# A change to a kernel

A Trainium2 kernel in raw Bass. Each change is traced through the code before it is run; then its result is given, and at the end why.

## The inputs

From the reference program:

~~~python
D_MODEL = 1024
BATCH = 1
SEQ = 256
DEPTH = 2
MEM_LEN = 256
HEAD_DIM = 64
SELF_WIDTH = 3 * D_MODEL // 4
N_MOBA_HEADS = SELF_WIDTH // HEAD_DIM
N_DIFF_HEADS = SELF_WIDTH // (2 * HEAD_DIM)
N_MEM_HEADS = 4
MEM_WIDTH = N_MEM_HEADS * HEAD_DIM
A_IN = 3 * SELF_WIDTH + MEM_WIDTH
B_IN = SELF_WIDTH + MEM_WIDTH
D_FF = 4 * D_MODEL
MOBA_BLOCK = 256
MOBA_TOPK = 3
Q_BLOCK = 128
MOBA_Q_CHUNK = 32
ROPE_THETA = 10000.0
EPS = 1e-6
NEG = -1e30
N_A_LAYERS = DEPTH // 2
N_B_LAYERS = DEPTH - N_A_LAYERS
DEPTH_2 = 1
CHUNK = 64
MIX_WIDTH = D_MODEL
A_WIDTH = MIX_WIDTH // 2
B_WIDTH = MIX_WIDTH - A_WIDTH
A_HEADS = A_WIDTH // HEAD_DIM
B_HEADS = B_WIDTH // HEAD_DIM
KV_LATENT = 128
IDX_HEADS = 4
IDX_DIM = 32
TOPK_MAX = 256
NUM_BUCKETS = 32
MAX_DISTANCE = 128
ROPE_BASE = 10000.0
RMS_EPS = 1e-6
GN_EPS = 1e-5
FFN_HIDDEN = ((-(-(8 * D_MODEL) // 3) + 255) // 256) * 256
IN_WIDTH = sum(IN_SIZES)
IN_OFFSETS = [int(o) for o in np.cumsum(IN_SIZES)[:-1]]
def setup_inputs(seed=0):
    out = dict(first_inputs(seed))
    for name, value in second_inputs(seed + 1).items():
        if name != "x":
            out[name + "_2"] = value
    return out
def setup_inputs(seed=0):
    import zlib
    import numpy as np
    out = dict(_drawn_inputs(seed))
    spreads = {}
    factors = {'a_lambda': 3.282,
     'a_mem_norm': 8.0,
     'kv_norm': 4.868,
     'b_norm_attn': 8.0,
     'b_mem_norm': 8.0,
     'q_norm_w_2': 8.0,
     'k_norm_w_2': 8.0,
     'kv_norm_w_2': 6.984,
     'rel_bias_2': 5.981,
     'ret_gn_w_2': 7.887,
     'ret_gn_b_2': 6.938,
     'norm2_w_2': 4.229}
    for name, (base, spread) in spreads.items():
        noise = np.random.default_rng([zlib.crc32(name.encode()), seed]).standard_normal(out[name].shape)
        drawn = base * np.exp(spread * noise) if base else spread * noise
        out[name] = __import__('jax').numpy.asarray(drawn.astype(out[name].dtype))
    for name, factor in factors.items():
        out[name] = (out[name] * factor).astype(out[name].dtype)
    return out
~~~

## The kernel

This version passes the check below. Parts that the changes do not touch are left out, as marked.

~~~python
from contextlib import ExitStack
import math
import numpy as np
import concourse.bass as bass
from concourse import mybir
F32 = mybir.dt.float32
F32R = mybir.dt.float32r
BF16 = mybir.dt.bfloat16
ACT = mybir.ActivationFunctionType
ALU = mybir.AluOpType
AX_X = mybir.AxisListType.X
P = 128
TOK = 256
NT = TOK // P
D = 1024
KT = D // P
DH = 64
COLS = 512
# ... lines 19 to 24 left out
CHUNKS = DFF // COLS
# ... lines 26 to 42 left out
SMALL = 292
# ... lines 44 to 46 left out
def shape_tables():
    half = DH // 2
    pos = np.arange(TOK, dtype=np.float32)[:, None]
# ... lines 50 to 64 left out
    t = np.arange(TOK, dtype=np.float64)[:, None]
# ... lines 66 to 69 left out
def build(nc, A, out):
# ... lines 71 to 89 left out
    STEPS = []
    count = Step()
    count.t, count.hi, count.chunk, count.s, count.o, count.item, count.resid = 0, 0, 0, 0, 0, 0, 0
    count.rstd, count.rope, count.exp, count.relu2, count.osq, count.ss = 0, 0, 0, 0, 0, 0
    count.decayed, count.w, count.dots = 0, 0, 0
    free = {}
    def add(kind):
        st = Step()
        st.kind = kind
        STEPS.append(st)
        return st
    ctx = ExitStack()
    with ctx:
# ... lines 103 to 106 left out
        raw = sb("raw", [P, RING, UK * COLS])
        whi = sb("whi", [P, RING, UK * COLS], F32R)
        wlo = sb("wlo", [P, RING, UK * COLS], F32R)
        x = sb("x", [P, NT, D])
        set_hi = [sb(f"set{i}_hi", [P, KT, TOK], F32R) for i in range(2)]
        set_lo = [sb(f"set{i}_lo", [P, KT, TOK], F32R) for i in range(2)]
        o_nat = sb("o_nat", [P, NT, D])
        zq = sb("zq", [P, 2, NT, COLS])
        rt = sb("rope_tmp", [P, 2, COLS])
        qk = sb("qk", [P, 24, TOK])
        v = sb("v", [P, NT, SELF])
        e = sb("e", [P, 2, COLS])
        wT = sb("wT", [P, 2, COLS])
        memkv = sb("memkv", [P, 2, COLS])
# ... lines 121 to 133 left out
        selmask = sb("selmask", [P, NT, TOK], BF16)
        stat = sb("stat", [P, STATS])
        newton = sb("newton", [P, 2, 16])
        minus_half = sb("minus_half", [P, 16])
        junk1 = sb("junk1", [P, P], BF16)
        rel8 = sb("rel8", [32, 8])
        mem_nat = o_nat
        hidden = zq[:, 0, :, :]
# ... lines 142 to 153 stand in the diff
        onehot = e[0:32, 0, :]
        biasvec = e[0:8, 1, :]
        grow = [qk[0:len(group) * KT, 23 - i, 0:P] for i, group in enumerate((GAINS[:FIRST], GAINS[FIRST:]))]
        headq = qk[:, 0:16, :].rearrange("p (b c) n -> p b c n", c=2)
        ncol = [0]
        def col(n):
            ncol[0] += n
            assert ncol[0] <= STATS, ncol
            return stat[:, ncol[0] - n:ncol[0]]
        pb = lambda n: ctx.enter_context(nc.psum_tensor(n, [P, COLS], F32))
        Pb = [pb(f"proj{i}") for i in range(2)]
        Tb = [pb(f"turn{i}") for i in range(2)]
        Sb = [pb(f"score{i}") for i in range(2)]
# ... lines 167 to 173 left out
        mul_done = sem("mul_done")
# ... lines 175 to 177 left out
        chunk_evac = sem("chunk_evac")
# ... lines 179 to 199 left out
        qsq_done = sem("qsq_done")
        decayed = sem("decayed")
        yc_done = sem("yc_done")
        ysq_done = sem("ysq_done")
# ... lines 204 to 240 left out
        def multiply(u, lhs, k0, use, bank, start, stop, hold=False, tiles=range(NT)):
            st = add("multiply")
            st.u, st.lhs, st.k0, st.use, st.bank, st.start = u, lhs, k0, use, bank, start
            st.stop, st.freed, st.tiles = stop, [free[bank, t] for t in range(NT)] if start else None, tiles
# ... lines 245 to 251 left out
        def half_around(action, us, h, lhs, use, bank="P"):
            done = multiply_around(action, us[h], lhs, UK * h, use, bank, h == 0, h == 1)
            split(us[h] + AHEAD)
            return done
        def evacuate(u, pieces, scale, slot_free=None, silu=False, bank="P"):
            st = add("evacuate")
            st.u, st.pieces, st.scale, st.chunk = u, pieces, scale, count.chunk
            st.slot_free, st.silu, st.bank = slot_free, silu, bank
            for t in range(NT):
                free[bank, t] = (chunk_evac, 2 * count.chunk + t + 1)
            count.chunk += 1
            return st
        def rope(slot, n, table):
            st = add("rope")
            st.slot, st.n, st.table, st.chunk, st.rope = slot, n, table, count.chunk, count.rope
# ... lines 267 to 293 left out
        def scores(kind, pair, t, q, k, need):
            it = Step()
            it.kind, it.pair, it.t, it.q, it.k, it.need = kind, pair, t, q, k, need
            it.n, it.buf, it.i, it.nm = P * (t + 1), len(ITEMS) % 2, len(ITEMS), col(2)
            it.rs, it.before = col(2), ITEMS[-2] if len(ITEMS) > 1 else None
            if kind == "mem":
                it.n = TOK
            if kind == "diff":
                both = (col(2), col(2)) if t == 0 else ITEMS[-1].both
# ... lines 303 to 331 left out
        def residual(half, bank, u, scale):
            st = add("residual")
            st.half, st.bank, st.u, st.scale, st.r = half, bank, u, scale, count.resid
            count.resid += 2
            for t in range(NT):
                free[bank, t] = (resid_done, st.r + t + 1)
            return st
        def statistics(src, ready, factor=None, kind="plain"):
            st = add("statistics")
            st.src, st.ready, st.n, st.ss, st.rs = src, ready, count.rstd, col(2), col(2)
            st.what, st.factor = kind, factor
            if kind == "final":
                st.ss2, st.r2 = col(2), col(2)
            st.sums = count.ss
            count.ss += 2 if kind == "final" else 1
# ... lines 347 to 360 left out
        def out_units(w, rows=(0, 512)):
            return [unit(w, r, [(c, COLS)]) for r in rows for c in (0, COLS)]
        def mul_chunk_half(us, h, lhs, uses, bank="P", mixed=()):
# ... lines 364 to 386 left out
        ev = evacuate(memA[1], mem_pieces(0), rs_mem)
# ... lines 388 to 403 left out
        ev = evacuate(vm[1], [((0, 256), lambda t: v[:, t, 512:768]), ((256, 512), lambda t: zq[:, 0, t, 0:256])],
# ... lines 405 to 411 left out
        multiply(v0[0], 0, 0, x1[0], "P", True, False, hold=True, tiles=[0])
# ... lines 413 to 415 left out
        multiply(v0[0], 0, 0, x1[0], "P", True, False, hold=True, tiles=[1])
# ... lines 417 to 421 left out
        ev = evacuate(v0[1], [((0, 512), lambda t: v[:, t, 0:512])], rs_x)
# ... lines 423 to 444 left out
            multiply(memB[h], 1, UK * h, mB[h], "P", h == 0, h == 1, hold=True, tiles=[t])
# ... lines 446 to 465 left out
        ev = evacuate(memB[1], mem_pieces(1), rs_mem, slot_free=zfree[1])
# ... lines 467 to 495 left out
        def memory_keys():
            return turn_heads(zq[:, 1], [0, 1], mem_keys, chunk_ready(memB_chunk))[-1]
# ... lines 498 to 500 left out
        def mlp_units(w_up, w_down):
            base = len(UNITS)
            up = lambda j: [unit(w_up, h * UK * P, [(j * COLS, COLS)]) for h in range(2)]
            down = lambda j: [unit(w_down, j * COLS, [(c * COLS, COLS)]) for c in range(2)]
# ... lines 505 to 530 left out
        def mlp_end(base, gain, scale):
# ... lines 532 to 535 left out
            r0 = residual(0, "S", ul, scale)
# ... lines 537 to 540 left out
            return a, residual(1, "O", ul + 1, scale), ul + 1
        sc, base = mlp(A["a_w_up"][0], A["a_w_down"][0], 1, uses_a, r, g_at("a_norm_mlp"))
        a0, r1, last = mlp_end(base, g_at("b_norm_attn"), sc)
# ... lines 544 to 555 left out
        evacuate(q1[1], [((0, 512), lambda t: zq[:, 1, t, :])], rs_b, slot_free=zfree[1])
        r1_ = rope(1, 256, rope1)
        turn_kv = lambda h: turn_operand(x, h, [(g_at("kv_norm"), 0, UK * h)], (resid_done, r1.r + 2), 2 * last + 2)[-1]
        xk = [half_around(lambda: turn_kv(h), q0, h, 1, xb[h], "O") for h in range(2)]
        evacuate(q0[1], [((0, 512), lambda t: zq[:, 0, t, :])], rs_b, slot_free=zfree[0], bank="O")
        r0_ = rope(0, 512, rope1)
        qm_use = half_around(lambda: turn_heads(zq[:, 1], [0, 1, 2, 3], heads(0, 4, 4), rope_ready(r1_.rope))[-1],
# ... lines 563 to 566 left out
        evacuate(k0[1], [((0, 512), lambda t: zq[:, 1, t, :])], rs_b, slot_free=zfree[1])
# ... lines 568 to 570 left out
        q_use = turn_heads(zq[:, 0], [0, 1, 2, 3], heads(0, 0, 4), rope_ready(r0_.rope))[-1]
        zfree[0] = q_use + 1
        memV = (chunk_evac, 2 * memB_chunk + 2)
        mul_chunk_half(kv1, 0, 0, xk, mixed=(m[2], m[3]))
        attend(m[0], memV); attend(m[1], memV); turn_weights(m[2]); turn_weights(m[3])
        k_use = turn_heads(zq[:, 1], [0, 1, 2, 3], pairs(0, 16, 4), rope_ready(r2_.rope))[-1]
# ... lines 577 to 582 left out
        ev = evacuate(kv1[1], [((0, 256), lambda t: zq[:, 0, t, 0:256]), ((256, 512), lambda t: v[:, t, 0:256])],
                      rs_b, slot_free=zfree[0])
        v_first = (chunk_evac, 2 * ev.chunk + 2)
# ... lines 586 to 589 left out
        k2_use = turn_heads(zq[:, 0], [0, 1], pairs(0, 20, 2), rope_ready(r3_.rope))[-1]
# ... lines 591 to 594 left out
        ev = evacuate(v1[1], [((0, 512), lambda t: v[:, t, 256:768])], rs_b)
        v_all = (chunk_evac, 2 * ev.chunk + 2)
# ... lines 597 to 607 left out
        st = add("late_loads")
        st.o, st.e = count.o, ITEMS[-1].exp + 1
        sc, base = mlp(A["b_w_up"][0], A["b_w_down"][0], 0, uses_a, r, g_at("b_norm_mlp"))
        a0, r1, last = mlp_end(base, g_at("norm1_w_2"), sc)
        w = A["w_in_2"][0]
        sm = [unit(w, h * UK * P, [(512, SMALL)]) for h in range(2)]
        at = 512 + SMALL
        kb, qb, vb, qa, gb = (chunk_units(w, [(c, COLS)]) for c in (at + COLS, at, at + 2 * COLS, 0, at + 3 * COLS))
# ... lines 616 to 619 left out
        add("bias_load").u = last
# ... lines 621 to 623 left out
        ev = evacuate(sm[1], [((0, SMALL), lambda t: zs[:, t, :])], rs_2)
        small = add("small_norm")
        small.chunk, small.ss, small.rs = ev.chunk, col(2), col(2)
        mul_chunk_half(kb, 1, 0, xb, "S")
        evacuate(kb[1], [((0, 512), lambda t: zq[:, 1, t, :])], rs_2, slot_free=zfree[1], bank="S")
# ... lines 629 to 637 left out
        evacuate(qb[1], [((0, 512), lambda t: zq[:, 0, t, :])], rs_2, slot_free=zfree[0], bank="O")
        rq = rope(0, 512, rope2)
        def index_scores(t):
            n = P * (t + 1)
            per = COLS // n
            st = add("index_scores")
            st.t, st.n, st.per, st.use, st.banks, st.dots = t, n, per, sn_use, [], count.dots
            st.m8, st.ind = col(8), col(4)
            for b in range(4 // per):
                count.dots += 1
                st.banks.append(s_use((dots_done, count.dots)))
            return st
        def retention_scores(p, after):
            st = add("retention_scores")
            st.p, st.use, st.banks, st.after = p, max(kb_use, qb_use), [], after
            for a in range(2):
                count.decayed += 1
                st.banks.append(s_use((decayed, count.decayed)))
        def retention_out(p):
            st = add("retention_out")
            st.p, st.need = p, vr_need
            st.o, st.o_free = o_use()
            return o_full, st.o + 1
        def idx_item(p, t):
            return scores("idx", p, t, p, qk[:, Q_KA, :], max(ka_use, qa_use))
        def select(ix, first, last):
            st = add("select")
            st.st, st.rounds = ix, (first, last)
# ... lines 666 to 668 left out
            multiply(us[h], 0, UK * h, use[h], "P", h == 0, h == 1, hold=True, tiles=[t])
# ... lines 670 to 672 left out
        kava.use, kava.s, kava.ss, kava.rs = sn_use, s_use((kava_done, 1)), col(2), col(2)
# ... lines 674 to 678 left out
        i1 = index_scores(1)
        kb_use = turn_heads(zq[:, 1], [0, 1, 2, 3], heads(0, 4, 4), rope_ready(rk.rope))[-1]
        zfree[1] = kb_use + 1
        step("index_sum", i1)
        tile(vb, 1, 0, xb)
        select(i0, 0, 4)
# ... lines 685 to 687 left out
        ev = evacuate(vb[1], [((0, 512), lambda t: v[:, t, 0:512])], rs_2)
        vr_need = (chunk_evac, 2 * ev.chunk + 2)
        qb_use = turn_heads(zq[:, 0], [0, 1, 2, 3], pairs(0, Q_QB, 4), rope_ready(rq.rope))[-1]
# ... lines 691 to 693 left out
        r = retention_out(0)
        retention_scores(1, r)
        select(i0, 4, 8)
        tile(qa, 0, 1, xb)
        split(qa[0] + AHEAD)
        r = retention_out(1)
        retention_scores(2, r)
        ka_use = turn_heads(sn[:, :, 0, :].rearrange("p t n -> p t n"), [0], pairs(0, Q_KA, 1),
                            lambda t: (ka_done, t + 1))[-1]
# ... lines 703 to 718 stand in the diff
        split(gb[0] + AHEAD)
        tile(gb, 1, 0, xb)
        qa_use = turn_heads(zq[:, 0], [0, 1, 2, 3], heads(0, 0, 4), lambda t: (qn_done, t + 1))[-1]
        zfree[0] = qa_use + 1
        st = add("gain_load")
        st.free = zfree[0]
        step("group_scale", group)
        tile(gb, 1, 1, xb)
# ... lines 727 to 729 left out
        evacuate(gb[1], [((0, 512), lambda t: zq[:, 1, t, :])], rs_2, slot_free=zfree[1], silu=True)
        group.gate = (chunk_evac, 2 * count.chunk)
        turn_weights(d[0]); turn_weights(d[1])
        d += [idx_item(2, 0), idx_item(3, 0)]
        step("group_gate", group)
# ... lines 735 to 737 left out
        o2 = turn_operand(o_nat, 1, [(None, 1, UK)], (ob_done, 2), 0)[-1]
# ... lines 739 to 741 left out
        multiply(ua, 1, UK, o2, "P", True, False, hold=True, tiles=[0])
# ... lines 743 to 745 left out
        multiply(ua, 1, UK, o2, "P", True, False, hold=True, tiles=[1])
        mix(d[6]); mix(d[7]); turn_weights(d[6]); turn_weights(d[7])
        split(ua + AHEAD)
        multiply(ub, 1, UK, o2, "S", True, False, hold=True, tiles=[0])
        attend(d[6], va_need)
        o_a = attend(d[7], va_need)
        o1 = turn_operand(o_nat, 0, [(None, 1, 0)], (o_evac, o_a), 0)[-1]
        multiply(ub, 1, UK, o2, "S", True, False, hold=True, tiles=[1])
# ... lines 754 to 779 left out
        st = add("ffn")
        st.base, st.uset, st.hset, st.t0, st.hi0 = fbase, 1, 0, count.t, count.hi
        st.relu0, st.rs = count.relu2, rs_f
        st.freed = {b: [free[b, t] for t in range(NT)] for b in "PSO"}
        st = add("store")
        st.u, st.rs, st.r = len(UNITS) - 1, rs_f, count.resid
# ... lines 786 to 802 left out
        def _(sp):
# ... lines 804 to 810 left out
            def load_mlp(base, w_up, w_down):
                with sp.Fori(0, CHUNKS - 1) as j:
                    for c in range(4):
# ... lines 814 to 817 left out
                        for i in range(2):
                            if c < 2:
                                rows = (c * UK + 2 * i) * P
                                src = w_up[rows:rows + 2 * P, bass.ds(j * COLS + COLS, COLS)]
                            else:
                                src = w_down[bass.ds(j * COLS + 2 * i * P, 2 * P), (c - 2) * COLS:(c - 1) * COLS]
# ... lines 824 to 841 left out
            def load_gains(group):
                names = (GAINS[:FIRST], GAINS[FIRST:])[group]
                for i, g in enumerate(names):
                    g_ap = A[g] if len(A[g].shape) == 1 else A[g][0]
                    sp.dma_start(grow[group][i * KT:(i + 1) * KT, :], g_ap.rearrange("(k p) -> k p", p=P))\
                      .then_inc(gains_landed[group], 16)
            def load_constants():
# ... lines 849 to 852 left out
                sp.dma_start(rt[:, 0, 0:256], A["a_lambda"][0].rearrange("a d -> (a d)").partition_broadcast(P))\
# ... lines 854 to 865 left out
            def load_memory(h):
                cols = slice(h * COLS, (h + 1) * COLS)
# ... lines 868 to 887 left out
            last = STEPS[-1]
            for i, (half, t) in enumerate((c, t) for c in range(2) for t in range(NT)):
                sp.wait_ge(resid_done, last.r + i + 1)
                sp.dma_start(out_rows[:, t, half * COLS:(half + 1) * COLS], x[:, t, half * COLS:(half + 1) * COLS])\
# ... lines 892 to 894 left out
        def _(pool):
# ... lines 896 to 900 left out
            def inverse_rms(dst, ss, n, eps=EPS):
                width = dst.shape[1]
                var, r2 = newton[:, 0, 0:width], newton[:, 1, 0:width]
                behind(pool.tensor_scalar(var, ss, 1.0 / n, eps, ALU.mult, ALU.add))
# ... lines 905 to 910 left out
            def inverse_of_sums(dst, ss, n, eps=EPS):
                sums[0] += 1
                pool.wait_ge(sum_done, sums[0])
                inverse_rms(dst, ss, n, eps).then_inc(inverse_done, 1)
            def do_rope(st):
                nh = st.n // DH
                for t in range(NT):
                    pool.wait_ge(chunk_evac, 2 * (st.chunk - 1) + t + 1)
                    if st.rope or t:
                        pool.wait_ge(rope_done, 2 * st.rope + t)
                    z = zq[:, st.slot, t, 0:st.n].rearrange("p (h d) -> p h d", d=DH)
                    zh = zq[:, st.slot, t, 0:st.n].rearrange("p (h x d) -> p h x d", x=2, d=DH // 2)
                    t1 = rt[:, 0, 0:st.n].rearrange("p (h d) -> p h d", d=DH)
                    t2 = rt[:, 1, 0:st.n].rearrange("p (h x d) -> p h x d", x=2, d=DH // 2)
                    cos = st.table[:, t, 0:64].unsqueeze(1).broadcast_to([P, nh, DH])
                    pool.tensor_tensor(t1, z, cos, ALU.mult)
                    for i in range(2):
                        sin = st.table[:, t, 64 + 32 * i:96 + 32 * i].unsqueeze(1).broadcast_to([P, nh, DH // 2])
                        last = pool.tensor_tensor(t2[:, :, i, :], zh[:, :, 1 - i, :], sin, ALU.mult)
                    behind(last)
                    pool.tensor_tensor(zq[:, st.slot, t, 0:st.n], rt[:, 0, 0:st.n], rt[:, 1, 0:st.n], ALU.add)\
                        .then_inc(rope_done, 1)
            for st in STEPS:
# ... lines 934 to 958 left out
                elif st.kind == "statistics":
                    pool.wait_ge(ss_done, st.sums + 1)
                    ins = inverse_rms(st.rs, st.ss, D)
                    if st.what == "square":
                        behind(ins)
                        ins = pool.tensor_tensor(st.rs, st.rs, st.rs, ALU.mult)
                    ins.then_inc(rstd_done, 1)
                    if st.what == "final":
                        pool.wait_ge(ss_done, st.sums + 2)
                        behind(inverse_rms(st.r2, st.ss2, D))
                        pool.tensor_tensor(st.rs, st.rs, st.r2, ALU.mult).then_inc(rstd_done, 1)
                elif st.kind == "diff_norm":
                    pool.wait_ge(osq_done, st.items[1].osq)
                    inverse_rms(st.ors, st.oss, P).then_inc(inverse_done, 1)
                elif st.kind == "late_loads":
# ... lines 974 to 1002 stand in the diff
            def split_hi(u):
                if u >= N_UNITS:
                    return
                act.wait_ge(landed[slot[u]], 32 * fills[u])
                if prev[u] is not None:
                    act.wait_ge(mul_done, 2 * prev[u] + 2)
                act.activation(shaped(whi, u), shaped(raw, u), ACT.Copy).then_inc(hi_done, 1)
            def split_hi_loop(u, j, j0, per):
# ... lines 1011 to 1013 left out
            def mlp_chunk(st, j, peel, last=False):
# ... lines 1015 to 1021 left out
                if last:
                    hidden_hi(st, j + 1, 0, 2)
                one(u0 + 3)
            def relu(multiplied, bank=Pb):
                for t in range(NT):
                    act.wait_ge(mul_done, multiplied + (t + 1))
                    act.activation(hidden[:, t, :], bank[t][:], ACT.Relu).then_inc(relu_done, 1)
# ... lines 1029 to 1036 left out
            def hidden_hi(st, j, k0, per):
                for b in range(2):
                    act.wait_ge(t_full, j * 2 + (st.t0 + b + 1))
                    k = k0 + per * b
                    act.activation(set_hi[st.uset][:, k:k + per, :], Tb[(st.t0 + b) % 2][:, 0:per * TOK], ACT.Copy)\
                       .then_inc(t_hi, 1)
            def silu(st, multiplied, bank=Pb):
                for t in range(NT):
                    act.wait_ge(mul_done, multiplied + (t + 1))
                    act.activation(zq[:, 1, t, 0:FCHUNK], bank[t][:, 0:FCHUNK], ACT.Silu, scale=st.rs.rs[:, t:t + 1])\
                       .then_inc(silu_done, 1)
            def biases(h):
                return bass.AP(bias_dram.tensor, h * 512, [[1, P], [512, 4], [1, TOK]])
            banks = {"P": Pb, "S": Sb, "O": Ob}
            for st in STEPS:
# ... lines 1052 to 1057 left out
                elif st.kind == "statistics":
# ... lines 1059 to 1061 left out
                    for r, ss in enumerate([st.ss, st.ss2] if st.what == "final" else [st.ss]):
                        if r:
                            act.wait_ge(x_normed, 1)
                        for t in range(NT):
                            ins = act.activation(junk[:, t, :], st.src[:, t, :], ACT.Square, accum_out=ss[:, t:t + 1])
                        ins.then_inc(ss_done, 1)
                elif st.kind == "turn_operand":
                    for b in range(2):
# ... lines 1070 to 1073 left out
                        for g, s, k0 in st.gains:
# ... lines 1075 to 1077 left out
                            else:
                                kk = 4 * st.half + 2 * b
                                act.wait_ge(gain_cols, 1 if g < FIRST * KT else 3)
                                for i in range(2):
                                    ins = act.activation(set_hi[s][:, k + i, :], Tb[n % 2][:, i * TOK:(i + 1) * TOK],
                                                         ACT.Copy, scale=gcol[:, g + kk + i:g + kk + i + 1])
                        ins.then_inc(t_hi, 1)
                elif st.kind == "evacuate":
                    act.wait_ge(rstd_done, st.scale.n_done)
                    for t in range(NT):
# ... lines 1088 to 1090 left out
                        for i, ((a, b), dst) in enumerate(st.pieces):
                            ins = act.activation(dst(t), banks[st.bank][t][:, a:b], ACT.Silu if st.silu else ACT.Copy,
                                                 scale=st.scale.rs[:, t:t + 1])
                        ins.then_inc(chunk_evac, 1)
# ... lines 1095 to 1112 left out
                elif st.kind == "scores":
# ... lines 1114 to 1119 left out
                    for c in range(2):
                        dst = e[:, it.buf, c * it.n:(c + 1) * it.n]
                        src = Sb[it.s % 2][:, c * it.n:(c + 1) * it.n]
                        ins = act.activation(dst, src, ACT.Exp, bias=it.nm[:, c:c + 1], scale=SCALE,
                                             accum_out=it.rs[:, c:c + 1])
                    ins.then_inc(exp_done, 1)
                elif st.kind == "attend":
                    it = st.it
                    if it.kind == "diff":
# ... lines 1129 to 1131 left out
                        act.activation(junk1[:], Ob[it.o % 2][:, 0:P], ACT.Square, accum_out=it.oss).then_inc(osq_done, 1)
# ... lines 1133 to 1140 left out
                    act.wait_ge(t_full, st.free)
                    for i, g in enumerate(("ret_gn_w_2", "ret_gn_b_2")):
                        act.dma_start(gn[:, i, :], A[g][0].partition_broadcast(P)).then_inc(gn_landed, 16)
                elif st.kind == "index_scores":
                    for b in range(4 // st.per):
                        s = st.banks[b][0]
                        act.wait_ge(s_full, s + 1)
                        if st.t == 1 and b == 0:
                            act.wait_ge(dots_used, 1)
# ... lines 1150 to 1155 stand in the diff
                    for t in range(NT):
                        act.activation(sn[:, t, 1, 0:DH], Sb[s % 2][:, t * P:t * P + DH], ACT.Copy)
                        ins = act.activation(v[:, t, 512:512 + DH], Sb[s % 2][:, t * P + DH:t * P + P], ACT.Copy)
                    ins.then_inc(kava_done, 1)
                elif st.kind == "mlp":
                    relu(2 * (st.base + 1), Ob)
                    mlp_chunk(st, 0, 0)
                    with act.Fori(1, CHUNKS - 2) as j:
                        mlp_chunk(st, j, 1)
                    mlp_chunk(st, CHUNKS - 2, CHUNKS - 2, last=True)
                elif st.kind == "ffn":
                    act.wait_ge(rstd_done, st.rs.n_done)
# ... lines 1168 to 1174 left out
        def _(pe):
# ... lines 1176 to 1192 left out
            banks = {"P": Pb, "S": Sb, "O": Ob}
            def turn_gains(group):
                n = (FIRST, len(GAINS) - FIRST)[group] * KT
                pe.wait_ge(gains_landed[group], 16 * (n // KT))
                if group:
                    pe.wait_ge(gain_cols, 1)
                pe.transpose(Sb[gain_s[group] % 2][:, 0:n], grow[group], ident[0:n, 0:n]).then_inc(s_full, 1)
# ... lines 1200 to 1207 left out
            def mlp_chunk(st, j, peel, first, last=False):
# ... lines 1209 to 1222 left out
                for c, b in enumerate("SO"):
                    u = u0 + 2 + c
                    pe.wait_ge(lo_done, at(u + 1, 4))
                    for t in range(NT):
                        if first:
                            wait(st.freed[b][t])
                        half_unit(u, t, st.uset, UK, banks[b][t], first, False)
                    if last and c == 0:
# ... lines 1231 to 1240 left out
            def ffn_down(st, u, k0, first, last, between=None):
                wh, wl = shaped(whi, u), shaped(wlo, u)
                for c, b in enumerate("SO"):
                    for t in range(NT):
                        if first:
                            wait(st.freed[b][t])
                        for k in range(2):
                            cs = slice(c * COLS, (c + 1) * COLS)
                            ins = products(banks[b][t][:], set_hi[st.uset][:, k0 + k, tok(t)],
                                           set_lo[st.uset][:, k0 + k, tok(t)],
                                           wh[:, k, cs], wl[:, k, cs], first and k == 0, last and k == 1)
                        if last or c == 1:
# ... lines 1253 to 1278 left out
            for st in STEPS:
# ... lines 1280 to 1295 left out
                elif st.kind == "multiply":
                    wait_turned(st.use)
                    pe.wait_ge(lo_done, st.u + 1)
                    for t in st.tiles:
                        if st.start:
                            wait(st.freed[t])
                        half_unit(st.u, t, st.lhs, st.k0, banks[st.bank][t], st.start, st.stop)
# ... lines 1303 to 1311 left out
                elif st.kind == "scores":
# ... lines 1313 to 1318 left out
                    S = Sb[it.s % 2]
# ... lines 1320 to 1344 left out
                elif st.kind == "attend":
# ... lines 1346 to 1350 left out
                    O = Ob[it.o % 2]
# ... lines 1352 to 1372 left out
                elif st.kind == "index_scores":
                    wait_turned(st.use)
                    for b, (s, freed) in enumerate(st.banks):
# ... lines 1376 to 1389 left out
                elif st.kind == "retention_scores":
                    wait_turned(st.use)
                    for a, (s, freed) in enumerate(st.banks):
                        wait(freed)
                        n = TOK - a * P
                        for c in range(2):
                            ins = pe.matmul(Sb[s % 2][:, c * n:(c + 1) * n], headq[:, 4 + st.p, c, tok(a)],
                                            qk[:, Q_QB + st.p, a * P:TOK], start=True, stop=True)
                        ins.then_inc(s_full, 1)
                elif st.kind == "retention_out":
# ... lines 1400 to 1402 left out
                    for t in range(NT):
                        for c in range(2):
                            h = 2 * st.p + c
                            for a in range(t + 1):
                                n = TOK - a * P
                                wt = rt[:, a, c * n + (t - a) * P:c * n + (t - a + 1) * P]
# ... lines 1409 to 1421 left out
        def _(dve):
# ... lines 1423 to 1436 left out
            def relu2(st, j, bank=Pb):
                for t in range(NT):
                    dve.wait_ge(relu_done, j * 2 + (st.relu0 + t + 1))
                    dve.tensor_tensor(hidden[:, t, :], hidden[:, t, :], bank[t][:], ALU.mult).then_inc(relu2_done, 1)
            def gated(st, j, bank=Pb):
                for t in range(NT):
                    dve.wait_ge(silu_done, j * 2 + (t + 1))
                    dve.tensor_tensor(hidden[:, t, 0:FCHUNK], zq[:, 1, t, 0:FCHUNK], bank[t][:, FCHUNK:2 * FCHUNK],
                                      ALU.mult).then_inc(relu2_done, 1)
            def hidden_lo(st, j, k0, per):
                for b in range(2):
                    dve.wait_ge(t_hi, j * 2 + (st.hi0 + b + 1))
                    ks = slice(k0 + per * b, k0 + per * b + per)
                    dve.tensor_tensor(set_lo[st.uset][:, ks, :], Tb[(st.t0 + b) % 2][:, 0:per * TOK]
                                      .rearrange("p (k n) -> p k n", k=per), set_hi[st.uset][:, ks, :],
                                      ALU.subtract).then_inc(t_evac[(st.t0 + b) % 2], 1)
            def mlp_chunk(st, j, peel, last=False):
# ... lines 1454 to 1460 left out
                if last:
# ... lines 1462 to 1472 left out
            heads_view = lambda ap, n=8: ap.rearrange("p (h d) -> p h d", h=n)
            spread = lambda ap, n: ap.unsqueeze(2).broadcast_to([P, ap.shape[1], n])
            for st in STEPS:
# ... lines 1476 to 1479 left out
                elif st.kind == "constants":
# ... lines 1481 to 1491 left out
                    dve.tensor_reduce(lam[:, 0:2], lamprod, AX_X, ALU.add).then_inc(lam_sum, 1)
# ... lines 1493 to 1520 left out
                elif st.kind == "statistics":
                    if st.what == "final":
# ... lines 1523 to 1525 left out
                        for t in range(NT):
                            ins = dve.scalar_tensor_tensor(out=x[:, t, :], in0=x[:, t, :], scalar=st.rs[:, t:t + 1],
                                                           in1=fgb, op0=ALU.mult, op1=ALU.mult)
                        ins.then_inc(x_normed, 1)
                elif st.kind == "scores":
                    it = st.it
                    dve.wait_ge(s_full, it.s + 1)
                    S = Sb[it.s % 2][:, 0:2 * it.n].rearrange("p (c n) -> p c n", c=2)
                    behind(dve.tensor_reduce(it.nm, S, AX_X, ALU.max))
                    dve.tensor_scalar(it.nm, it.nm, -SCALE, None, ALU.mult)\
                       .then_inc(nmax_done, 1)
                elif st.kind == "mix":
                    it = st.it
                    dve.wait_ge(exp_done, it.exp + 1)
                    ins = dve.reciprocal(it.rs, it.rs)
                    if it.kind == "diff":
                        behind(ins)
                        behind(dve.tensor_tensor(it.rs[:, 1:2], it.rs[:, 1:2], lam[:, 4:5], ALU.mult))
                        e0, e1 = e[:, it.buf, 0:it.n], e[:, it.buf, it.n:2 * it.n]
                        behind(dve.tensor_scalar(e1, e1, it.rs[:, 1:2], None, ALU.mult))
                        ins = dve.scalar_tensor_tensor(out=e0, in0=e0, scalar=it.rs[:, 0:1], in1=e1,
                                                       op0=ALU.mult, op1=ALU.subtract)
                    ins.then_inc(w_done, 1)
                elif st.kind == "attend":
                    it = st.it
                    O = Ob[it.o % 2][:, 0:P]
                    at = it.pair * P + (SELF if it.kind == "mem" else 0)
                    dst = o_nat[:, it.t, at:at + P]
                    if it.kind != "diff":
                        dve.wait_ge(o_full, it.o + 1)
                        dve.wait_ge(w_done, it.w)
                        dve.tensor_tensor(heads_view(dst, 2), heads_view(O, 2), spread(it.rs, DH), ALU.mult)\
                           .then_inc(o_evac, 1)
                elif st.kind == "diff_norm":
                    wait_inverse()
                    for it in st.items:
                        dve.scalar_tensor_tensor(out=o_nat[:, it.t, it.pair * P:(it.pair + 1) * P],
                                                 in0=Ob[it.o % 2][:, 0:P], scalar=it.ors, in1=subln[:],
                                                 op0=ALU.mult, op1=ALU.mult).then_inc(o_evac, 1)
                elif st.kind == "residual":
                    if st.scale is not None:
                        dve.wait_ge(rstd_done, st.scale.n_done)
                    for t in range(NT):
                        dve.wait_ge(mul_done, 2 * st.u + t + 1)
                        xs = x[:, t, st.half * COLS:(st.half + 1) * COLS]
                        if st.scale is None:
                            ins = dve.tensor_tensor(xs, xs, bank_of[st.bank][t][:], ALU.add)
                        else:
                            ins = dve.scalar_tensor_tensor(out=xs, in0=bank_of[st.bank][t][:],
                                                           scalar=st.scale.rs[:, t:t + 1], in1=xs,
                                                           op0=ALU.mult, op1=ALU.add)
                        ins.then_inc(resid_done, 1)
                elif st.kind == "mlp":
                    relu2(st, 0, Ob)
                    mlp_chunk(st, 0, 0)
                    with dve.Fori(1, CHUNKS - 2) as j:
                        mlp_chunk(st, j, 1)
                    mlp_chunk(st, CHUNKS - 2, CHUNKS - 2, last=True)
# ... lines 1584 to 1590 stand in the diff
                    for t in range(NT):
                        z = heads_view(zq[:, 0, t, :])
                        dve.tensor_tensor(z, z, spread(st.st.rs[:, 8 * t:8 * t + 8], DH), ALU.mult).then_inc(qn_done, 1)
                elif st.kind == "small_norm":
                    for t in range(NT):
                        dve.wait_ge(chunk_evac, 2 * st.chunk + t + 1)
                        c = zs[:, t, 0:P]
                        ins = dve.tensor_tensor_reduce(sn[:, t, 2, :], c, c, 1.0, 0.0, ALU.mult, ALU.add,
                                                       st.ss[:, t:t + 1])
# ... lines 1600 to 1606 left out
                    for t in range(NT):
                        dve.scalar_tensor_tensor(out=sn[:, t, 2, :], in0=zs[:, t, 0:P], scalar=st.rs[:, t:t + 1],
                                                 in1=kvn[:], op0=ALU.mult, op1=ALU.mult).then_inc(sn_done, 1)
                elif st.kind == "shared_key_sum":
                    dve.wait_ge(kava_done, 1)
                    for t in range(NT):
                        ka = sn[:, t, 1, 0:DH]
                        ins = dve.tensor_tensor_reduce(sn[:, t, 2, 0:DH], ka, ka, 1.0, 0.0, ALU.mult, ALU.add,
                                                       st.st.ss[:, t:t + 1])
                    ins.then_inc(sum_done, 1)
                elif st.kind == "shared_key_norm":
                    kv = st.st
                    wait_inverse()
                    for t in range(NT):
                        for c in range(2):
                            ins = dve.scalar_tensor_tensor(out=sn[:, t, 0, c * DH:(c + 1) * DH], in0=sn[:, t, 1, 0:DH],
                                                           scalar=kv.rs[:, t:t + 1], in1=qkn[:, 0, :],
                                                           op0=ALU.mult, op1=ALU.mult)
                        ins.then_inc(ka_done, 1)
                elif st.kind == "index_sum":
                    ix = st.st
                    t, n = ix.t, ix.n
                    behind(dve.tensor_scalar(ix.ind, zs[:, t, 2 * P + 32:SMALL], IDX_W_SCALE, None, ALU.mult))
                    dve.wait_ge(dots_done, ix.dots + len(ix.banks))
                    sc = score[t]
# ... lines 1632 to 1640 left out
                elif st.kind == "select":
                    ix = st.st
                    t, n = ix.t, ix.n
                    bufs = [score[t], work[:, 0:n]]
# ... lines 1645 to 1650 left out
                elif st.kind == "retention_scores":
                    for a, (s, _) in enumerate(st.banks):
                        dve.wait_ge(s_full, s + 1)
                        n = TOK - a * P
                        dve.wait_ge(*st.after)
                        for c in range(2):
                            h = 2 * st.p + c
                            o = c * n
                            dst, src = rt[:, a, o:o + n], Sb[s % 2][:, o:o + n]
# ... lines 1660 to 1666 left out
                elif st.kind == "retention_out":
                    dve.wait_ge(o_full, st.o + 1)
                    for t in range(NT):
                        at = 512 + st.p * P
                        ins = dve.tensor_tensor(heads_view(o_nat[:, t, at:at + P], 2),
                                                heads_view(Ob[st.o % 2][:, tok(t)], 2),
                                                spread(dec[:, t, 2 * st.p:2 * st.p + 2], DH), ALU.mult)
                    ins.then_inc(o_evac, 1)
                elif st.kind == "group_center":
                    dve.wait_ge(o_evac, st.o)
                    for t in range(NT):
                        y, mu = heads_view(o_nat[:, t, 512:1024]), st.mu[:, 8 * t:8 * t + 8]
                        behind(dve.tensor_reduce(mu, y, AX_X, ALU.add))
                        behind(dve.tensor_scalar(mu, mu, 1.0 / DH, None, ALU.mult))
                        dve.tensor_tensor(y, y, spread(mu, DH), ALU.subtract).then_inc(yc_done, 1)
                elif st.kind == "group_sum":
                    group = st.st
                    for t in range(NT):
                        dve.wait_ge(ysq_done, t + 1)
                        ins = dve.tensor_reduce(group.va[:, 8 * t:8 * t + 8], heads_view(rt[:, t, :]), AX_X, ALU.add)
                    ins.then_inc(sum_done, 1)
                elif st.kind == "group_scale":
                    group = st.st
                    wait_inverse()
                    for t in range(NT):
                        y = heads_view(o_nat[:, t, 512:1024])
                        dve.tensor_tensor(y, y, spread(group.rs[:, 8 * t:8 * t + 8], DH), ALU.mult).then_inc(yn_done, 1)
# ... lines 1694 to 1703 stand in the diff
                    ffn_chunk(st, 0, 0)
                    with dve.Fori(1, FCHUNKS - 2) as j:
                        ffn_chunk(st, j, 1)
                    ffn_chunk(st, FCHUNKS - 2, FCHUNKS - 2)
                    hidden_lo(st, FCHUNKS - 1, 2, 1)
                elif st.kind == "store":
                    dve.wait_ge(rstd_done, st.rs.n_done)
                    for i, (c, t) in enumerate((c, t) for c in range(2) for t in range(NT)):
                        dve.wait_ge(mul_done, 2 * st.u + i + 1)
                        xs = x[:, t, c * COLS:(c + 1) * COLS]
                        dve.scalar_tensor_tensor(out=xs, in0=bank_of["SO"[c]][t][:], scalar=st.rs.rs[:, t:t + 1],
                                                 in1=xs, op0=ALU.mult, op1=ALU.add).then_inc(resid_done, 1)
def kernel(**inputs):
# ... lines 1717 to 1724 left out
    out = nc.dram_tensor("out_0", (1, TOK, D), F32, kind="ExternalOutput").ap()
    build(nc, aps, out)
    return run_bass_kernel_spmd(nc, [arrays], core_ids=[0]).results[0]["out_0"]
~~~

## The check

Each version is built for the chip and then run in the instruction-level simulator with its race detector on. The run must end, and the outputs must be finite and agree with the reference within bounds. A version can fail by a data race, a semaphore race, a deadlock, NaN or inf, wrong values, a read of memory that it has not written, or a refusal by the build. The simulator fills memory that was never written with NaN and refuses most reads of bytes that still belong to an earlier tile.

## Change 1, to the kernel above

~~~diff
--- before.py
+++ after.py
@@ -142,12 +142,13 @@
         zs = o_nat[:, 0, 0:2 * SMALL].rearrange("p (t n) -> p t n", t=2)
         sn = o_nat[:, 1, 0:768].rearrange("p (t b n) -> p t b n", t=2, b=3)
         relu_dots = wT[:, :, :].rearrange("p a b -> p (a b)").rearrange("p (h n) -> p h n", h=4)
-        score = [o_nat[:, 0, SMALL + 4:SMALL + 4 + P], o_nat[:, 0, 0:TOK]]
+        score = [o_nat[:, 0, SMALL + 4:SMALL + 4 + P], e[:, 1, COLS - TOK:COLS]]
         work = wT[:, 1, COLS - TOK:COLS]
         btoep = [memkv[:, :, :].rearrange("p a b -> p (a b)").rearrange("p (h n) -> p h n", h=4),
                  set_lo[1][:, 0:4, :].bitcast(F32)]
         fgb = qk[:, 16:20, :].rearrange("p a b -> p (a b)")
         gn = zq[:, 0, :, :]
+        query_sq = zq[:, 1, :, :]
         junk = wT[:, :, :].rearrange("p a b -> p (a b)").bitcast(BF16).rearrange("p (t n) -> p t n", t=NT)
         lamrow = rt[:, 0, 0:256].rearrange("p (a b d) -> p a b d", a=2, b=2)
         lamprod = rt[:, 0, 256:384].rearrange("p (a d) -> p a d", a=2)
@@ -703,16 +704,17 @@
         tile(qa, 1, 0, xb)
         r = retention_out(2)
         retention_scores(3, r)
-        select(i1, 0, 8)
+        select(i1, 0, 4)
         tile(qa, 1, 1, xb)
         split(qa[1] + AHEAD)
         ev = evacuate(qa[1], [((0, 512), lambda t: zq[:, 0, t, :])], rs_2, slot_free=zfree[0])
         qn = add("query_norm")
-        qn.chunk, qn.ss, qn.rs = ev.chunk, col(16), col(16)
-        qn.after = retention_out(3)
+        qn.ev, qn.ss, qn.rs = ev, col(16), col(16)
+        last = retention_out(3)
+        group = add("group_center")
+        group.o, group.mu, group.va, group.rs = last[1], col(16), col(16), col(16)
+        select(i1, 4, 8)
         step("query_scale", qn)
-        group = add("group_center")
-        group.o, group.mu, group.va, group.rs = qn.after[1], col(16), col(16), col(16)
         tile(gb, 0, 0, xb)
         step("group_sum", group)
         tile(gb, 0, 1, xb)
@@ -974,29 +976,20 @@
                     pool.wait_ge(o_evac, st.o)
                     pool.memset(qk[:, 0:16, :], 0.0).then_inc(heads_zeroed, 1)
                 elif st.kind == "query_norm":
-                    pool.wait_ge(*st.after)
-                    for t in range(NT):
-                        pool.wait_ge(chunk_evac, 2 * st.chunk + t + 1)
-                        pool.tensor_tensor(rt[:, t, :], zq[:, 0, t, :], zq[:, 0, t, :], ALU.mult).then_inc(qsq_done, 1)
                     inverse_of_sums(st.rs, st.ss, DH)
                 elif st.kind == "small_norm":
                     inverse_of_sums(st.rs, st.ss, P)
                 elif st.kind == "shared_key_sum":
                     inverse_of_sums(st.st.rs, st.st.ss, DH)
-                elif st.kind == "group_center":
-                    for t in range(NT):
-                        pool.wait_ge(yc_done, t + 1)
-                        y = o_nat[:, t, 512:1024]
-                        pool.tensor_tensor(rt[:, t, :], y, y, ALU.mult).then_inc(ysq_done, 1)
                 elif st.kind == "group_sum":
                     inverse_of_sums(st.st.rs, st.st.va, DH, GN_EPS)
                 elif st.kind == "group_gate":
                     y = o_nat[:, 0, 512:1024]
                     pool.wait_ge(yn_done, 1)
-                    pool.wait_ge(*st.st.gate)
                     pool.wait_ge(gn_landed, 32)
                     behind(pool.tensor_tensor(y, y, gn[:, 0, :], ALU.mult))
                     behind(pool.tensor_tensor(y, y, gn[:, 1, :], ALU.add))
+                    pool.wait_ge(*st.st.gate)
                     pool.tensor_tensor(y, y, zq[:, 1, 0, :], ALU.mult).then_inc(ob_done, 1)
         @block.scalar
         def _(act):
@@ -1150,6 +1143,15 @@
                         act.activation(relu_dots[:, b * st.per:(b + 1) * st.per, 0:st.n],
                                        Sb[s % 2][:, 0:st.per * st.n].rearrange("p (h n) -> p h n", h=st.per),
                                        ACT.Relu, scale=IDX_SCALE).then_inc(dots_done, 1)
+                elif st.kind == "query_norm":
+                    act.wait_ge(chunk_evac, 2 * st.ev.chunk + 2)
+                    for t in range(NT):
+                        act.activation(query_sq[:, t, :], banks[st.ev.bank][t][:], ACT.Square,
+                                       scale=st.ev.scale.rs[:, t:t + 1]).then_inc(qsq_done, 1)
+                elif st.kind == "group_center":
+                    for t in range(NT):
+                        act.wait_ge(yc_done, t + 1)
+                        act.activation(rt[:, t, :], o_nat[:, t, 512:1024], ACT.Square).then_inc(ysq_done, 1)
                 elif st.kind == "shared_kv":
                     s = st.s[0]
                     act.wait_ge(s_full, s + 1)
@@ -1584,7 +1586,7 @@
                 elif st.kind == "query_norm":
                     for t in range(NT):
                         dve.wait_ge(qsq_done, t + 1)
-                        ins = dve.tensor_reduce(st.ss[:, 8 * t:8 * t + 8], heads_view(rt[:, t, :]), AX_X, ALU.add)
+                        ins = dve.tensor_reduce(st.ss[:, 8 * t:8 * t + 8], heads_view(query_sq[:, t, :]), AX_X, ALU.add)
                     ins.then_inc(sum_done, 1)
                 elif st.kind == "query_scale":
                     wait_inverse()
@@ -1694,10 +1696,10 @@
                 elif st.kind == "group_gate":
                     y = o_nat[:, 1, 512:1024]
                     dve.wait_ge(yn_done, 2)
-                    dve.wait_ge(*st.st.gate)
                     dve.wait_ge(gn_landed, 32)
                     behind(dve.tensor_tensor(y, y, gn[:, 0, :], ALU.mult))
                     behind(dve.tensor_tensor(y, y, gn[:, 1, :], ALU.add))
+                    dve.wait_ge(*st.st.gate)
                     dve.tensor_tensor(y, y, zq[:, 1, 1, :], ALU.mult).then_inc(ob_done, 1)
                 elif st.kind == "ffn":
                     gated(st, 0, Ob)
~~~

### Trace

1. The hunks in order.
   - Views: `score[1]` moves from `o_nat[:, 0, 0:TOK]` to `e[:, 1, 256:512]`. The new name `query_sq` is `zq[:, 1]`, two tiles of 512 columns.
   - Schedule: `select(i1, 0, 8)` becomes rounds 0–4 and 4–8, with the second half after `group_center`. `qn.ev` replaces `qn.chunk`, and `qn.after` goes. `group_center` moves before `query_scale`.
   - Pool: the two squaring loops (`qsq_done`, `ysq_done`) go, with the waits on `st.after`, `chunk_evac` and `yc_done`. The gate wait moves two instructions later.
   - ScalarE: it gains `query_norm` (PSUM bank to `query_sq`, `qsq_done`) and `group_center` (`o_nat` to `rt`, `ysq_done`).
   - VectorE: the `query_norm` reduction reads `query_sq`, and its gate wait also moves later.

2. `score[1]` in `e`. The width is `COLS - (COLS - TOK)` = 256, equal to n for t=1. Does another name use those bytes then? `biasvec = e[0:8, 1, :]` does, early. `biases(h)` is defined in the ScalarE block and reads `bias_dram`, which points to ScalarE handling the bias loads at `bias_load`, before its index scores; the code that drains `biasvec` is left out. VectorE writes the score after `dots_done`, which ScalarE raises after that step. No printed line makes a conflict. The printed writer of `e` after it is `Exp` of an idx item. The printed `idx_item` calls need `qa_use`, assigned after both selects, and `Exp` consumes `it.nm`, which VectorE makes later in its queue. Nothing here fails on the printed lines.

3. Splitting select. `bufs = [score[t], work[:, 0:n]]` has two members, and `i0` already runs as 0–4 and 4–8 with VectorE work between. Four rounds is an even number. Between the halves of `i1`, VectorE now runs `query_norm` and `group_center`, which write `ss`, `mu` and `o_nat[:, t, 512:1024]`. None of these is `e`, `work` or `m8`. The old `score[1]` in `o_nat` columns 0:256 was also disjoint from 512:1024. The round body is left out; the split itself shows no conflict.

4. New `query_sq` writes: is `zq[:, 1]` free? Its last tenant is the key chunk, turned at `kb_use`. ScalarE's squares follow its own `evacuate(qa[1], ..., slot_free=zfree[0])`. The printed order puts the `qb_use` turn after the `kb_use` turn. A `t_full` wait for the later turn would cover the earlier one, though the line that sets `zfree[0]` and the evacuation's wait are left out. At the other end the gate evacuation overwrites `zq[:, 1]`. Before it, ScalarE runs `group_center`, with `act.wait_ge(yc_done, t + 1)`. VectorE raises `yc_done` after its `query_norm` reductions. The overwrite of the buffer therefore follows its last reader's place in the queue.

5. `rt` as the group square. ScalarE writes `rt[:, t, :]` after `yc_done` reaches 1 and then 2. VectorE reaches that after `dve.wait_ge(o_evac, st.o)` with `st.o = last[1]`, so retention output 3 is evacuated and TensorE has finished reading `rt` as weights. The query squares no longer live in `rt`, so the removed pool wait on `st.after` guarded nothing that remains. `group_sum` reads `rt` after `ysq_done`. Closed.

6. Sums and inverses. Pool's `query_norm` now only calls `inverse_of_sums`, in the order query, then group. VectorE raises `sum_done` in that order and `wait_inverse` is met first by `query_scale`, then by `group_scale`. The counts match. The later gate wait still precedes the one instruction on each engine that reads `zq[:, 1]` as gate.

7. The new PSUM read. ScalarE runs:
   `act.wait_ge(chunk_evac, 2 * st.ev.chunk + 2)`, then for t=0,1 `act.activation(query_sq[:, t, :], banks[st.ev.bank][t][:], ACT.Square, ...)`.
   `evacuate(qa[1], ...)` takes the default `bank="P"`, so the source is `Pb[0]`, then `Pb[1]`. The operand is legal: ScalarE may read PSUM. Who may write those banks next? In the printed order it is `tile(gb, 0, 0, xb)`, whose multiply is printed as `multiply(us[h], 0, UK * h, use[h], "P", h == 0, ...)`, so start is true for h=0.

8. What releases the bank? `multiply` stores `st.freed = [free[bank, t] ...]`, and `evacuate` set `free[bank, t] = (chunk_evac, 2 * count.chunk + t + 1)`. Call the evacuated chunk c. TensorE's first gate product for t=0 waits for `chunk_evac` 2c+1, and for t=1 2c+2. The Square of `Pb[0]` only begins after 2c+2. The release for t=0 is thus raised before the Square of the same bank starts. `add("query_norm")` sets `ev`, `ss` and `rs` and leaves `free` unchanged. No printed line makes TensorE wait on `qsq_done`.

9. Does an indirect chain hold TensorE back? Its gate multiply waits on `wait_turned(st.use)` for `xb`, turned long before, and on `lo_done` for `gb[0]`. Units run qa, then gb, so `gb[0]` follows `qa[1]`. `split(qa[1] + AHEAD)` stands before the evacuation, and with a positive `AHEAD` the split of `gb[0]` is ahead of it too. The split after the Square is `split(gb[0] + AHEAD)`, for a later unit.

10. The TensorE step between is `retention_out(3)`. It needs decayed weights from VectorE's `retention_scores(3)`, which stands before VectorE's `query_norm`, and a score or output bank released by earlier work. Neither depends on the Square. The first TensorE dependence on the query norm is `turn_heads(... (qn_done, t + 1))`, which comes after `tile(gb, 1, 0, xb)`, too late for tile (0, 0). So no chain was found.

11. The pair is therefore a ScalarE read of `Pb[0]` against a TensorE write with start, and the same for `Pb[1]` under `tile(gb, 0, 1, xb)`. The old code squared `zq[:, 0]` in SBUF, so `chunk_evac` was a complete release then. The Trainium skill's PSUM page says two engines on one bank and quadrant at once raise a collision, and asks for semaphore guarding by bank. Its architecture page says engines are ordered through semaphores alone.

12. Weighing. The views, counts and reordered steps hold on the printed lines. The missing order between the Square on banks P and the gate matmuls exists on every schedule, whichever lands first. If the matmul overtook, query norms would also go wrong, but the unordered access is met before any output comparison. The forecast is a data race on the projection banks.

Verdict before the run: it fails with a data race (chance of passing: 6 in 100).

### Result

The version failed with a data race.

~~~text
PsumBankConflict: PSUM bank conflict (core 0): Activation READ(proj0) and the earlier PE WRITE(proj0) both use PSUM bank 0, partitions 0-31, and nothing orders them: the earlier instruction is PE instruction #3269 and engine Activation is only synchronized with PE instructions through #3251.
Prior Instruction I-5377 :  PE Matmult out=[dt.float32@proj0_set:[[512, 128], [1, 512]]] in=[dt.float32r@whi_set+5632:[[8192, 128], [1, 512]], dt.float32r@set0_lo_set+768:[[2048, 128], [1, 128]]] start_tensor_calc=False stop_tensor_calc=False tile_size=(128, 128) tile_position=(0, 0)  update:S[mul_done]++1
Current Instruction I-1900 : ACT Activation wait:S[chunk_evac]>=34 out=[dt.float32@zq_set+1024:[[2048, 128], [1, 512]]] in=[dt.float32@proj0_set:[[512, 128], [1, 512]], 0, dt.float32@stat_set+179:[[340, 128], [1, 1]], 0] func=ActivationFunctionType.Square  update:S[qsq_done]++1
~~~

## Trying a fix

Steps 8 and 11 found it: the Square (I-1900, `chunk_evac` >= 34) reads `proj0` while gate matmul I-5377 needed only `chunk_evac` 33. The repair must make `qsq_done` the bank's release, so `free` is updated once `qn.ev` is set.

~~~diff
--- before.py
+++ after.py
@@ -711,4 +711,5 @@
         qn = add("query_norm")
         qn.ev, qn.ss, qn.rs = ev, col(16), col(16)
+        free.update({(ev.bank, t): (qsq_done, t + 1) for t in range(NT)})
         last = retention_out(3)
         group = add("group_center")
~~~

`tile(gb, 0, 0, xb)` and `tile(gb, 0, 1, xb)` now store `qsq_done` 1 and 2, so each first gate product follows the Square of its bank, which itself follows both evacuations. ScalarE reaches the Squares without any gate product, so no cycle appears. The left-out `wait` likely takes any semaphore pair, as for `resid_done`. The remaining risk is a fault behind this one, in `e` or in the left-out select body. Chance of passing: 88 in 100.

The patched version passed the check.

The pass confirms that `qsq_done` 1 and 2, recorded before the gate tiles are scheduled, order the first gate products behind the Squares; the patched version was not run on a chip. It cures the fault and keeps all of change 1. The guess that the left-out `wait` takes any semaphore pair held.

## Why change 1 failed

The rule: for a writer on another engine, a PSUM bank and quadrant is free only when its last reader is done, and a wait of that writer, direct or through a chain of other waits, must order it behind that reader. It comes from the Trainium skill's PSUM page, which asks for semaphore guarding by bank.

A chip would be harmed if the two overlap: the same page says colliding accesses are not arbitrated, raise `PSUM_COLLISION` and mostly return wrong data; a finished overwrite would give wrong norms.

The trace in hindsight. The forecast was right. Steps 7 and 8 decided it.

Step 12 says the missing order "exists on every schedule, whichever lands first", and the message agrees for the one schedule that was run: PE came first there, and nothing ordered the pair. Steps 9 and 10 looked for an indirect chain while the body of `wait_turned` and parts of `tile` were left out; the result settles that none ordered the pair.

Steps 2, 3 and 4 rested on left-out lines: the bias loads, the select body, and the `zq[:, 1]` release. The patched version keeps those three changes, so the check found no fault there.

To carry over. When a change adds a second reader of a PSUM bank, check that the next matmul into that bank is ordered after the new read as well as after the old one, either by the semaphore value that releases the bank or by another chain of waits.
